# A change to a kernel

A Trainium2 kernel in Tile. Each change is traced through the code before it is run; then its result is given, and at the end why.

## The inputs

From the reference program:

~~~python
D_MODEL = 1024
BATCH = 1
SEQ = 512
DEPTH = 1
N_MIXERS = 4
CHUNK = 64
CONV_K = 5
PLE_DIM = 256
GDN_QK_HEADS = 8
GDN_V_HEADS = 16
GDN_HEAD_DIM = 128
GDN_KEY_WIDTH = GDN_QK_HEADS * GDN_HEAD_DIM
GDN_VAL_WIDTH = GDN_V_HEADS * GDN_HEAD_DIM
GDN_CONV_CH = 2 * GDN_KEY_WIDTH + GDN_VAL_WIDTH
GDN_IN = GDN_CONV_CH + GDN_VAL_WIDTH + 4 * GDN_V_HEADS
M2_D_INNER = 2 * D_MODEL
M2_HEAD_DIM = 64
M2_HEADS = M2_D_INNER // M2_HEAD_DIM
M2_GROUPS = 4
M2_HEADS_PER_GROUP = M2_HEADS // M2_GROUPS
M2_STATE = 128
M2_CONV_CH = M2_D_INNER + 2 * M2_GROUPS * M2_STATE
M2_IN = M2_D_INNER + M2_CONV_CH + 2 * M2_HEADS
HG_EXPAND = 128
HG_HEADS = D_MODEL // HG_EXPAND
HG_WIDTH = HG_HEADS * HG_EXPAND
HG_IN = 5 * HG_WIDTH
GLA_HEADS = 4
GLA_KEY_WIDTH = D_MODEL // 2
GLA_VAL_WIDTH = D_MODEL
GLA_K = GLA_KEY_WIDTH // GLA_HEADS
GLA_V = GLA_VAL_WIDTH // GLA_HEADS
GLA_GATE_RANK = 16
GLA_GATE_TEMP = 16.0
GLA_IN = 2 * GLA_KEY_WIDTH + 2 * GLA_VAL_WIDTH + 2 * GLA_GATE_RANK
~~~

## The kernel

This version passes the check below. Parts that the changes do not touch are left out, as marked.

~~~python
from contextlib import ExitStack
import concourse.bass as bass
import concourse.tile as tile
from concourse import mybir
from concourse._compat import with_exitstack
F32 = mybir.dt.float32
F32R = mybir.dt.float32r
BF16 = mybir.dt.bfloat16
I32 = mybir.dt.int32
AF = mybir.ActivationFunctionType
OP = mybir.AluOpType
AX = mybir.AxisListType
PSUM = bass.MemoryType.PSUM
P = 128
S = 512
D = 1024
KT = 8
NC_ = 4
NH = 16
NP = 8
ALPHA = 2.0 ** 0.25
EPS = 1e-6
LN_EPS = 1e-5
NEG = -1.0e30
NZ = (6, 5, 5, 0)
OVQ = 3
# ... lines 27 to 32 stand in the diff
ORD = 2
GE = "V"
BKK = 2
BK = 6
BW = 3
BKQ = 2
BSOL = 1
@with_exitstack
def program(ctx: ExitStack, tc: tile.TileContext, a: dict, out: bass.AP, dbg=None):
    nc = tc.nc
# ... lines 43 to 62 stand in the diff
    wk = tr.enter_context(tc.tile_pool(name="wk", bufs=2, side="right"))
    dramp = ctx.enter_context(tc.tile_pool(name="dramp", bufs=1, space=bass.MemoryType.DRAM))
    ab_pool = tl.enter_context(tc.tile_pool(name="ab_pool", bufs=2, side="left"))
    sol = tl.enter_context(tc.tile_pool(name="sol", bufs=1, side="left"))
    xr2 = [ab_pool.tile([P, 4, S], F32, name="E") for _ in range(2)]
    xh = big.tile([P, KT, S], F32R, name="xh")
    xl = big.tile([P, KT, S], F32R, name="xl")
    wab = wp.tile([P, KT, 64], F32, name="wr", bufs=2)
    nc.sync.dma_start(wab, a["w_ab"])
    pab = psum.tile([P, NC_, 64], F32, name="pmisc", bufs=1)
    for kt in range(KT):
        xr = xr2[kt // 4][:, kt % 4]
        nc.sync.dma_start(xr, a["xT"][:, kt, :])
        A.activation(xh[:, kt], xr, AF.Copy)
        V.tensor_tensor(xl[:, kt], xr, xh[:, kt].bitcast(F32), op=OP.subtract)
        for c in range(NC_):
            T.matmul(pab[:, c, :], xr[:, c * P:(c + 1) * P], wab[:, kt, :],
                     start=(kt == 0 and c == 0), stop=(kt == KT - 1), skip_group_check=True)
    sm = tr.enter_context(tc.tile_pool(name="sm", bufs=1, side="right"))
    def sq(n, shape=(P, NC_, 32)):
        return sm.tile(list(shape), F32, name=n)
# ... lines 84 to 87 left out
    V.tensor_scalar(beta, beta, 1.0, None, op0=OP.add)
    V.reciprocal(beta, beta)
    tmp4 = wk.tile([P, 4, NC_, 32], F32, name="zs")
    e1, u1, d1, m1 = (tmp4[:, i] for i in range(4))
    A.activation(e1, ax, AF.Abs)
    A.activation(e1, e1, AF.Exp, scale=-1.0)
    V.tensor_scalar(u1, e1, 1.0, None, op0=OP.add)
# ... lines 95 to 97 left out
    V.tensor_scalar(m1, d1, 0.0, None, op0=OP.is_equal)
# ... lines 99 to 103 left out
    V.tensor_scalar(ax, ax, 0.0, None, op0=OP.max)
# ... lines 105 to 112 left out
    pg = psum.tile([P, 3, NC_, 32], F32, name="pmisc", bufs=1)
# ... lines 114 to 122 left out
    ptg = psum.tile([32, NC_, P], F32, name="pmisc", bufs=1)
# ... lines 124 to 156 left out
    def project(src, parts, gate=None):
        ps = psum.tile([P, S], F32, name="pin")
# ... lines 159 to 180 left out
        A.activation(y, ps, AF.Copy, scale=cvw[:, m, 2:3])
# ... lines 182 to 186 left out
    def do_k(p, gate=None):
        ps = inproj(8 + p, gate)
        kcm[p] = hd.tile([P, S], F32, name="kcm", bufs=BK)
        conv_silu(ps, 8 + p, kcm[p])
        pt = psum.tile([P, NC_, P], F32, name="pmisc", bufs=1)
# ... lines 192 to 198 left out
        pk = psum.tile([P, NC_, P], F32, name="pmisc", bufs=1)
# ... lines 200 to 204 left out
    def do_q(p, gate=None):
        ps = inproj(p, gate)
        qcm[p] = hd.tile([P, S], F32, name="qcm", bufs=BK)
        conv_silu(ps, p, qcm[p])
        pt = psum.tile([P, NC_, P], F32, name="pmisc", bufs=1)
# ... lines 210 to 214 left out
        pk = psum.tile([P, NC_, P], F32, name="pmisc", bufs=1)
# ... lines 216 to 220 left out
    def do_v(h, gate=None):
        ps = inproj(16 + h, gate)
        vc = wk.tile([P, S], F32, name="vc", bufs=1)
        conv_silu(ps, 16 + h, vc)
        pt = psum.tile([P, NC_, P], F32, name="pmisc", bufs=1)
# ... lines 226 to 231 left out
    def norms(qt):
        ps = slice(2 * qt, 2 * qt + 2)
# ... lines 234 to 249 left out
        G.tensor_tensor(Nc, Nc, negb.to_broadcast([P, 32, 32]), op=OP.add)
# ... lines 251 to 280 left out
    def lay(qt, X):
# ... lines 282 to 291 left out
        def back(d, w, s, q):
            b = s.start // 32
            src = Tc[q].rearrange("p (h c w) i -> p w c h i", h=4, c=4)[:, w]
# ... lines 295 to 303 left out
    def build(qt, hf, Ec, T32, T64):
# ... lines 305 to 325 left out
        def back(d, w, s, q):
            src = Ec[q].rearrange("p (h c w) i -> p w c h i", h=4, c=4)[:, w, c0[d]:c0[d] + 2]
# ... lines 328 to 332 left out
        pq = psum.tile([P, 16, 32], F32, name="ps1")
# ... lines 334 to 340 left out
        for d in range(2):
            ds = slice(8 * d, 8 * d + 8)
# ... lines 343 to 345 left out
        pe = psum.tile([P, 16, 32], F32, name="ps2")
        pt = psum.tile([P, 16, 32], F32, name="ps1")
# ... lines 348 to 354 left out
        for d in range(2):
            ds = slice(8 * d, 8 * d + 8)
# ... lines 357 to 364 left out
        pq = psum.tile([P, 8, 64], F32, name="ps1")
# ... lines 366 to 370 left out
        A.activation(Q, pq, AF.Copy, scale=-1.0)
        pe = psum.tile([P, 8, 64], F32, name="ps2")
# ... lines 373 to 396 left out
                        p1 = psum.tile([P, 2, 2, P], F32, name="ps1")
# ... lines 398 to 411 left out
                    p2 = psum.tile([P, 2, P], F32, name="ps2")
# ... lines 413 to 421 left out
                        p4 = psum.tile([P, 2, P], F32, name="ps2")
# ... lines 423 to 431 left out
                    p3 = psum.tile([P, 2, P], F32, name="ps3", bufs=1)
# ... lines 433 to 441 left out
    def finish(p, sink=None):
# ... lines 443 to 451 left out
        f = wk.tile([P, NC_, 2], F32, name="ff")
        V.scalar_tensor_tensor(f, ms, 1.0 / P, rq2.to_broadcast([P, NC_, 2]), op0=OP.mult, op1=OP.mult)
        V.tensor_scalar(f, f, EPS, None, op0=OP.add)
        V.reciprocal(f, f)
        V.tensor_tensor(f, f, rq2.to_broadcast([P, NC_, 2]), op=OP.mult)
        A.activation(f, f, AF.Sqrt)
        G.tensor_tensor(oa, oa, f[:, :, :, None].to_broadcast([P, NC_, 2, P]), op=OP.mult)
        for e in range(2):
            h = 2 * p + e
            pt = psum.tile([P, NC_, P], F32, name="pmisc", bufs=1)
# ... lines 462 to 468 left out
            else:
                oh, ol = sink[e]
                A.activation(oh, zs, AF.Copy)
                V.tensor_tensor(ol, zs, oh.bitcast(F32), op=OP.subtract)
    def do_z(h, gate=None):
        ps = inproj(32 + h, gate)
# ... lines 475 to 513 left out
    for qt in range(4):
# ... lines 515 to 536 left out
        if qt == 3:
# ... lines 538 to 540 left out
            for n in ("kcm", "qcm", "ktm"):
                ov.append(tuple(hd.tile([P, S], F32R, name=n, bufs=BK) for _ in range(2)))
            o2 = hd.tile([P, 2, S], F32R, name="nv", bufs=3)
            ov.append((o2[:, 0], o2[:, 1]))
            for h, (oh, ol) in enumerate(ov):
                o = wk.tile([P, S], F32, name="zs")
                nc.sync.dma_start(o, oz_dram[h])
                A.activation(oh, o, AF.Copy)
                V.tensor_tensor(ol, o, oh.bitcast(F32), op=OP.subtract)
            for m in range(8):
                ps = project(a["w_out"][m], ov)
                yc = wk.tile([P, S], F32, name="cv")
                A.activation(yc, ps, AF.Copy)
                pt = psum.tile([P, NC_, P], F32, name="pin")
                for c in range(NC_):
                    T.transpose(pt[:, c], yc[:, c * P:(c + 1) * P], ident)
                xm = wk.tile([P, NC_, P], F32, name="zs")
                nc.sync.dma_start(xm, a["x"][:, :, m * P:(m + 1) * P])
                V.scalar_tensor_tensor(xm, xm, ALPHA, pt, op0=OP.mult, op1=OP.add)
# ... lines 560 to 576 stand in the diff
    woh = p1.tile([P, 4, D], F32R, name="woh")
    wol = p1.tile([P, 4, D], F32R, name="wol")
    for h in range(4):
        for n in range(2):
            ns = slice(512 * n, 512 * n + 512)
            wr = p1.tile([P, 512], F32, name="wor", bufs=2)
            last_in.append(nc.sync.dma_start(wr, a["w_out2"][h][:, ns]))
            A.activation(woh[:, h, ns], wr, AF.Copy)
            V.tensor_tensor(wol[:, h, ns], wr, woh[:, h, ns].bitcast(F32), op=OP.subtract)
    for p in (6, 7):
        finish(p, [(oh4[:, 2 * (p - 6) + e], ol4[:, 2 * (p - 6) + e]) for e in range(2)])
    tr.close()
    rA = ExitStack()
    ringA = rA.enter_context(tc.tile_pool(name="ringA", bufs=RA, side="right", reuse_waits="tile"))
# ... lines 591 to 610 stand in the diff
    last_in.append(nc.sync.dma_start(lng, a["ln"][:, 0:2].to_broadcast([P, 2, D])))
    wr = rx.tile([P, KT, 36], F32, name="wr")
# ... lines 613 to 621 stand in the diff
                    T.matmul(ps[n], l[:, h, c * P:(c + 1) * P], r[:, h, 512 * n:512 * n + 512],
                             start=(h == 0 and k == 0), stop=(h == 3 and k == 2))
        for n in range(2):
            V.tensor_tensor(x1[:, c, 512 * n:512 * n + 512], x1[:, c, 512 * n:512 * n + 512], ps[n], op=OP.add)
# ... lines 626 to 632 stand in the diff
            A.activation(xT[:, 4 * n:4 * n + 4], pt, AF.Copy)
        for kt in range(KT):
            T.matmul(plg[:, c], xT[:, kt], wr[:, kt], start=(kt == 0), stop=(kt == KT - 1),
                     skip_group_check=True)
# ... lines 637 to 642 stand in the diff
    rxs.close()
    def rtile(shape, name, dt=F32, pool=None):
        return (pool or rt).tile([P] + list(shape), dt, name=name)
    lg = rtile((NC_, 36), "lg")
    V.tensor_tensor(lg, plg, br.to_broadcast([P, NC_, 36]), op=OP.add)
    gl = lg[:, :, 0:4]
    elog = lg[:, :, 4:36].rearrange("p c (g e) -> p c e g", g=4)
    IO32 = IO256[:, 0:32]
    def first_max(src, n, nm):
        mx = rtile((NC_, 1), "mx" + nm)
        V.tensor_reduce(mx[:, :, 0], src, axis=AX.X, op=OP.max)
        oh = rtile((NC_, n), "oh" + nm)
        V.tensor_tensor(oh, src, mx.to_broadcast([P, NC_, n]), op=OP.is_equal)
        V.tensor_tensor(oh, oh, DESC[:, None, 8 - n:8].to_broadcast([P, NC_, n]), op=OP.mult)
        km = rtile((NC_, 1), "km" + nm)
        V.tensor_reduce(km[:, :, 0], oh, axis=AX.X, op=OP.max)
        V.tensor_tensor(oh, oh, km.to_broadcast([P, NC_, n]), op=OP.is_equal)
        return mx, oh
# ... lines 661 to 664 left out
    V.tensor_reduce(el, et, axis=AX.X, op=OP.add)
    m1, oh1 = first_max(el, 8, "1")
    V.scalar_tensor_tensor(el, oh1, -3.0e38, el, op0=OP.mult, op1=OP.add)
    m2, oh2 = first_max(el, 8, "2")
    OH = rtile((2, NC_, 32), "OH")
    for k, o in enumerate((oh1, oh2)):
        V.tensor_tensor(OH[:, k].rearrange("p c (g e) -> p c g e", g=4),
                        ohg[:, :, :, None].to_broadcast([P, NC_, 4, 8]),
                        o[:, :, None, :].to_broadcast([P, NC_, 4, 8]), op=OP.mult)
    ohs = rtile((NC_, 32), "ohs", BF16)
    V.tensor_add(ohs, OH[:, 0], OH[:, 1])
# ... lines 676 to 682 stand in the diff
        for cc in range(c):
            T.matmul(prk[:, c], cb[:, 1], ohs[:, cc], start=(cc == 0), stop=False, skip_group_check=True)
        T.matmul(prk[:, c], cb[:, 0], ohs[:, c], start=(c == 0), stop=True, skip_group_check=True)
    cnt = rtile((1, 32), "cnt")
    V.tensor_copy(cnt, prk[:, NC_:])
    ci = rtile((1, 32), "ci", I32)
    V.tensor_scalar(ci, prk[:, NC_:], 1.0, -1.0, op0=OP.max, op1=OP.add)
    V.tensor_scalar(ci, ci, 5, None, op0=OP.arith_shift_right)
# ... lines 691 to 695 left out
    def of_token(tab, nm, tmp):
        r = rtile((2, NC_), nm)
        V.tensor_tensor(tmp, OH, tab[:, None].to_broadcast([P, 2, NC_, 32]), op=OP.mult)
        V.tensor_reduce(r, tmp, axis=AX.X, op=OP.add)
# ... lines 700 to 723 left out
    V.scalar_tensor_tensor(sel, b_, 3.0, tpre, op0=OP.add, op1=OP.add)
    dsel = rtile((2, NC_), "dsel")
    V.tensor_sub(dsel, tg, sel)
    V.scalar_tensor_tensor(dsel, b_, 0.0, dsel, op0=OP.is_equal, op1=OP.mult)
    V.tensor_add(sel, sel, dsel)
    main = rtile((2, NC_), "main")
    V.tensor_scalar(main, sel, 8.0, None, op0=OP.is_lt)
    sl = rtile((2, NC_), "sl")
    V.scalar_tensor_tensor(sl, sel, 32.0, u_, op0=OP.mult, op1=OP.add)
    gid = rtile((2, NC_), "gid")
    V.scalar_tensor_tensor(gid, tq, 256.0, sl, op0=OP.mult, op1=OP.add)
    V.scalar_tensor_tensor(gid, gid, 1.0, main, op0=OP.add, op1=OP.mult)
    sq_ = per.tile([P, 8, 8], F32, name="sq_")
    V.tensor_tensor(sq_, gid.rearrange("p k c -> p (k c)")[:, None, :].to_broadcast([P, 8, 8]),
                    Q1[:, :, None].to_broadcast([P, 8, 8]), op=OP.subtract)
    jf = rtile((8, 4, 3), "jf")
    V.tensor_tensor(jf, IO32[:, None, 0:4, None].to_broadcast([P, 8, 4, 3]),
                    pre[:, 0].rearrange("p (g q) -> p q g", g=4)[:, :, None, 1:4].to_broadcast([P, 8, 4, 3]),
                    op=OP.is_ge)
    jr = rtile((8, 4), "jr")
    V.tensor_reduce(jr, jf, axis=AX.X, op=OP.add)
    jsel = per.tile([P, 8, 4], I32, name="jsel")
    V.tensor_copy(jsel, jr)
    cw = rtile((2, NC_), "cw", pool=per)
    ge = rtile((NC_, 4), "ge")
    V.tensor_tensor(ge, gl, gm.to_broadcast([P, NC_, 4]), op=OP.subtract)
    e2 = rtile((NC_, 1), "e2")
    V.tensor_sub(e2, m2, m1)
    A.activation(ge, ge, AF.Exp)
    A.activation(e2, e2, AF.Exp)
    gp = rtile((NC_, 1), "gp")
    V.tensor_reduce(gp[:, :, 0], ge, axis=AX.X, op=OP.add)
    den = rtile((NC_, 1), "den")
# ... lines 757 to 783 stand in the diff
        sec = rtile((2, NC_), "sec")
        V.tensor_scalar(sec, sel, 4.0, None, op0=OP.is_ge)
        s128 = rtile((2, NC_), "s128")
        V.scalar_tensor_tensor(s128, sec, -128.0, sl, op0=OP.mult, op1=OP.add)
        col = rtile((2, NC_), "col")
        V.scalar_tensor_tensor(col, tq, 2.0, sec, op0=OP.mult, op1=OP.add)
        V.scalar_tensor_tensor(col, col, 1.0, main, op0=OP.add, op1=OP.mult)
        V.tensor_scalar(col, col, -1.0, None, op0=OP.add)
        hot = rtile((8, P), "hot", BF16)
        V.tensor_tensor(hot, IO256[:, None, 0:P].to_broadcast([P, 8, P]),
                        flat(s128)[:, :, None].to_broadcast([P, 8, P]), op=OP.is_equal)
# ... lines 795 to 801 stand in the diff
        V.tensor_scalar(lim, pre, -32.0, 160.0, op0=OP.mult, op1=OP.add)
        V.tensor_scalar(lim, lim, 32.0, None, op0=OP.max)
        nb = rtile((1, 32), "nb")
        V.tensor_sub(nb, cnt, lim)
        nbi = rtile((1, 32), "nbi", I32)
        V.tensor_scalar(nbi, nb, 0.0, 127.0, op0=OP.max, op1=OP.add)
        V.tensor_scalar(nbi, nbi, 7, None, op0=OP.arith_shift_right)
# ... lines 809 to 815 left out
            V.tensor_add(d_[:, :, o:], s_[:, :, o:], s_[:, :, :32 - o])
        inc = cum[:, 1]
        exc = rtile((1, 32), "exc")
# ... lines 819 to 827 stand in the diff
        ef = rtile((NL,), "ef")
        V.tensor_reduce(ef, le, axis=AX.X, op=OP.add)
        ei = rtile((NL,), "ei", I32)
        V.tensor_copy(ei, ef)
        elist = per.tile([P, 2, NL], I32, name="elist")
        V.tensor_scalar(elist[:, 0], ei, 7, None, op0=OP.bitwise_and)
        V.tensor_scalar(elist[:, 1], ei, 3, None, op0=OP.arith_shift_right)
# ... lines 835 to 837 left out
        oi = rtile((2, 2, NC_), "oi", I32)
        V.tensor_copy(oi[:, 0], tlim)
        V.tensor_scalar(oi[:, 1], oi[:, 0], 127, None, op0=OP.bitwise_and)
        V.tensor_scalar(oi[:, 0], oi[:, 0], 7, None, op0=OP.arith_shift_right)
# ... lines 842 to 845 left out
        hot = rtile((8, P), "hot", BF16)
        V.tensor_tensor(hot, IO256[:, None, 0:P].to_broadcast([P, 8, P]),
                        flat(of[:, 1])[:, :, None].to_broadcast([P, 8, P]), op=OP.is_equal)
        cols = rtile((8, 16), "cols")
        V.tensor_tensor(cols, IO32[:, None, 0:16].to_broadcast([P, 8, 16]),
                        flat(texc)[:, :, None].to_broadcast([P, 8, 16]), op=OP.is_equal)
        return ntot, elist, table(hot, cols, "o")
    pj_d = dramp.tile([P, NC_, D], F32, name="pjd")
    with tc.tile_pool(name="pjp", bufs=1, side="left", reuse_waits="tile") as pjp:
        pT = pjp.tile([P, 2, S], F32, name="pT")
        nc.sync.dma_start(pT, a["pT"])
        wpj = pjp.tile([P, 2, D], F32, name="wpj")
        nc.sync.dma_start(wpj, a["pe_p"])
# ... lines 859 to 885 stand in the diff
                    for n, x_ in enumerate((x1h, x1l)):
                        T.matmul(pt[:, i], x_[:, c, ks], At[:, c], start=(i == 0 and c == 0 and n == 0),
# ... lines 888 to 898 stand in the diff
        return ws
    def quad(ps, l, w, first, last):
# ... lines 901 to 919 stand in the diff
        if q == 0 and kt == 0:
            for j in last_in:
                after(i, j)
        return w
    def load_dn(q, n, f):
# ... lines 925 to 953 stand in the diff
                    kt = 4 * k4 + k
# ... lines 955 to 1051 stand in the diff
    x = f["x"][0]
    w = f["gdn_w_in"][0]
    t = np.ascontiguousarray
    i = np.arange(P)
    z = np.zeros((P, P), np.float32)
    cst = np.stack([np.where(m, np.float32(1), np.float32(0)) for m in (
        i[:, None] == i, i[:, None] <= i, i[:, None] < i, i[:, None] >= i, i[:, None] > i,
        z == 0)], axis=1).astype(np.float32)
    r = {
        "cst": t(cst),
        "xT": t(x.T.reshape(KT, P, S).transpose(1, 0, 2)),
        "w_in": t(w[:, :6144].reshape(KT, P, 48, P).transpose(2, 1, 0, 3)),
        "w_ab": t(w[:, 6144:].reshape(KT, P, 64).transpose(1, 0, 2)),
        "conv_w": t(f["gdn_conv_w"][0].reshape(5, 32, P).transpose(2, 1, 0)),
        "a_log": t(f["gdn_a_log"][0].reshape(1, 32)),
        "dt_bias": t(f["gdn_dt_bias"][0].reshape(1, 32)),
        "x": t(x.reshape(NC_, P, D).transpose(1, 0, 2)),
# ... lines 1069 to 1075 stand in the diff
                 .reshape(P, 8, 3).astype(np.float32)),
        "w_rt": t(np.concatenate([f["moe_w_group"][0], f["moe_w_router"][0]], axis=1)
                  .reshape(KT, P, 36).transpose(1, 0, 2)),
        "b_rt": t(np.concatenate([f["moe_b_group"][0], f["moe_b_router"][0]])[None, None]),
        "w_gu": t(np.concatenate([f["moe_w_gate"][0].reshape(4, 8, KT, P, 256),
                                  f["moe_w_up"][0].reshape(4, 8, KT, P, 256)], axis=4).transpose(1, 2, 3, 0, 4)),
        "w_dn": t(f["moe_w_down"][0].reshape(4, 8, 2, P, 2, 512).transpose(1, 2, 4, 3, 0, 5)),
        "pe_g": t(f["pe_w_gate"][0].reshape(KT, P, D)),
        "pT": t(f["p"][0, 0].T.reshape(2, P, S).transpose(1, 0, 2)),
        "pe_p": t(f["pe_w_proj"][0].reshape(2, P, D).transpose(1, 0, 2)),
# ... lines 1086 to 1101 left out
~~~

## The check

Each version is built for the chip and then run in the instruction-level simulator with its race detector on. The run must end, and the outputs must be finite and agree with the reference within bounds. A version can fail by a data race, a semaphore race, a deadlock, NaN or inf, wrong values, a read of memory that it has not written, or a refusal by the build. The simulator fills memory that was never written with NaN and refuses most reads of bytes that still belong to an earlier tile. Tile gives a tile its slot at its first write; tiles of one tag take their slots in the order in which the code first writes them, while other ready work may be reordered; a deadlock over slots is found when the kernel is built.

## Change 1, to the kernel above

~~~diff
--- before.py
+++ after.py
@@ -27,6 +27,8 @@
 RA = 8
 RB = 4
 WS = 3
+KQ = 4
+YB = 1
 HSOLVE = 0
 HBUILD = 0
 HSTEP = 500
@@ -43,20 +45,24 @@
     V, A, G, T = nc.vector, nc.scalar, nc.gpsimd, nc.tensor
     consts = ctx.enter_context(tc.tile_pool(name="consts", bufs=1, side="left"))
     psum = ctx.enter_context(tc.tile_pool(name="psum", bufs=2, space=PSUM))
+    def PT(shape, tag):
+        return psum.tile(shape, F32, name=tag, bufs=1 if tag in ("pmisc", "ps3") else 2)
+    ENG = mybir.EngineType
+    tl, tr = ExitStack(), ExitStack()
     cst = consts.tile([P, 6, P], F32, name="cst")
     nc.sync.dma_start(cst, a["cst"])
     ident, UI, US, LI, LS, ones = (cst[:, i, :] for i in range(6))
-    cvw = consts.tile([P, 32, 5], F32, name="cvw")
+    c1 = tl.enter_context(tc.tile_pool(name="c1", bufs=1, side="left"))
+    cvw = c1.tile([P, 32, 5], F32, name="cvw")
     nc.sync.dma_start(cvw, a["conv_w"])
-    gdnv = consts.tile([P, 2, 32], F32, name="gdnv")
+    gdnv = c1.tile([P, 2, 32], F32, name="gdnv")
     nc.sync.dma_start(gdnv[:, 0], a["a_log"].to_broadcast([P, 32]))
     nc.sync.dma_start(gdnv[:, 1], a["dt_bias"].to_broadcast([P, 32]))
-    nw = consts.tile([P, 1], F32, name="nw")
+    nw = c1.tile([P, 1], F32, name="nw")
     nc.sync.dma_start(nw, a["norm_w"])
-    negm = consts.tile([P, 2, P], F32, name="negm")
+    negm = c1.tile([P, 2, P], F32, name="negm")
     V.tensor_scalar(negm[:, 0], LS, NEG, None, op0=OP.mult)
     V.tensor_scalar(negm[:, 1], US, NEG, None, op0=OP.mult)
-    tl, tr = ExitStack(), ExitStack()
     big = tl.enter_context(tc.tile_pool(name="big", bufs=1, side="left"))
     wp = tl.enter_context(tc.tile_pool(name="wp", bufs=4, side="left"))
     hd = tr.enter_context(tc.tile_pool(name="hd", bufs=4, side="right"))
@@ -560,17 +566,16 @@
                 nc.sync.dma_start(xacc_d[:, :, m * P:(m + 1) * P], xm)
     tl.close()
     per = ctx.enter_context(tc.tile_pool(name="per", bufs=1, side="left", reuse_waits="tile"))
-    e0, e1 = ExitStack(), ExitStack()
-    p0 = e0.enter_context(tc.tile_pool(name="p0", bufs=1, side="left", reuse_waits="tile"))
+    e1 = ExitStack()
     p1 = e1.enter_context(tc.tile_pool(name="p1", bufs=1, side="left", reuse_waits="tile"))
     x1h = per.tile([P, NC_, D], F32R, name="x1h")
     x1l = per.tile([P, NC_, D], F32R, name="x1l")
-    ROW = per.tile([P, 272], F32, name="ROW")
-    nc.sync.dma_start(ROW, a["rows"].to_broadcast([P, 272]))
-    DESC, Q1, IO256 = ROW[:, 0:8], ROW[:, 8:16], ROW[:, 16:272]
+    ROW = per.tile([P, 528], F32, name="ROW")
+    nc.sync.dma_start(ROW, a["rows"].to_broadcast([P, 528]))
+    DESC, Q1, IO256, IO512 = ROW[:, 0:8], ROW[:, 8:16], ROW[:, 16:272], ROW[:, 16:528]
     VAL = per.tile([P, 8, 3], F32, name="VAL")
     nc.sync.dma_start(VAL, a["val"])
-    x1 = p0.tile([P, NC_, D], F32, name="x1")
+    x1 = per.tile([P, NC_, D], F32, name="x1")
     last_in = [nc.sync.dma_start(x1, xacc_d)]
     oh4 = p1.tile([P, 4, S], F32R, name="oh4")
     ol4 = p1.tile([P, 4, S], F32R, name="ol4")
@@ -591,20 +596,22 @@
     rts = ExitStack()
     rt = rts.enter_context(tc.tile_pool(name="rt", bufs=1, side="right", reuse_waits="tile"))
     x1d = dramp.tile([S, D], F32, name="x1d")
-    yd = dramp.tile([2 * S, D], F32, name="yd")
     def layernorm(dst, src, gb, pool):
         bs = pool.tile([P, 2, 6], F32, name="bs", bufs=2)
         for j in range(2):
             V.bn_stats(bs[:, j], src[:, j * 512:(j + 1) * 512])
         mv = pool.tile([P, 2], F32, name="mv", bufs=2)
         V.bn_aggr(mv, bs)
-        rs = pool.tile([P, 2], F32, name="rs", bufs=2)
-        V.tensor_scalar(rs[:, 0:1], mv[:, 1:2], LN_EPS, None, op0=OP.add)
-        V.reciprocal(rs[:, 0:1], rs[:, 0:1])
-        A.activation(rs[:, 0:1], rs[:, 0:1], AF.Sqrt)
-        V.tensor_scalar(rs[:, 1:2], mv[:, 0:1], -1.0, None, op0=OP.mult)
-        V.scalar_tensor_tensor(dst, src, rs[:, 1:2], gb[:, 0], op0=OP.add, op1=OP.mult)
-        V.scalar_tensor_tensor(dst, dst, rs[:, 0:1], gb[:, 1], op0=OP.mult, op1=OP.add)
+        x, y, t = (pool.tile([P, 1], F32, name=n, bufs=2) for n in ("lx", "ly", "lt"))
+        V.tensor_scalar(x, mv[:, 1:2], LN_EPS, None, op0=OP.add)
+        V.tensor_scalar(t.bitcast(I32), x.bitcast(I32), 1, None, op0=OP.arith_shift_right)
+        V.tensor_scalar(y.bitcast(I32), t.bitcast(I32), -1.0, float(0x5F3759DF), op0=OP.mult, op1=OP.add)
+        V.tensor_scalar(x, x, -0.5, None, op0=OP.mult)
+        for _ in range(3):
+            V.scalar_tensor_tensor(t, y, x, y, op0=OP.mult, op1=OP.mult)
+            V.scalar_tensor_tensor(y, t, 1.5, y, op0=OP.add, op1=OP.mult)
+        V.scalar_tensor_tensor(dst, src, mv[:, 0:1], gb[:, 0], op0=OP.subtract, op1=OP.mult)
+        V.scalar_tensor_tensor(dst, dst, y, gb[:, 1], op0=OP.mult, op1=OP.add)
     rxs = ExitStack()
     rx = rxs.enter_context(tc.tile_pool(name="rx", bufs=1, side="right", reuse_waits="tile"))
     lng = rx.tile([P, 2, D], F32, name="lng")
@@ -613,9 +620,9 @@
     nc.sync.dma_start(wr, a["w_rt"])
     br = rt.tile([P, 1, 36], F32, name="br")
     nc.sync.dma_start(br, a["b_rt"].to_broadcast([P, 1, 36]))
-    plg = psum.tile([P, NC_, 36], F32, name="ps2")
+    plg = PT([P, NC_, 36], "ps2")
     for i, c in enumerate((1, 2, 0, 3)):
-        ps = [psum.tile([P, 512], F32, name="ps1" if i % 2 else "pin") for _ in range(2)]
+        ps = [PT([P, 512], "ps1" if i % 2 else "pin") for _ in range(2)]
         for h in range(4):
             for n in range(2):
                 for k, (l, r) in enumerate(((oh4, woh), (oh4, wol), (ol4, woh))):
@@ -626,7 +633,7 @@
         layernorm(x1[:, c], x1[:, c], lng, rx)
         xT = rx.tile([P, KT, P], F32, name="xT", bufs=2)
         for n in range(2):
-            pt = psum.tile([P, 4, P], F32, name="pmisc", bufs=1)
+            pt = PT([P, 4, P], "pmisc")
             for k in range(4):
                 kt = 4 * n + k
                 T.transpose(pt[:, k], x1[:, c, kt * P:(kt + 1) * P], ident)
@@ -637,6 +644,7 @@
         A.activation(x1h[:, c], x1[:, c], AF.Copy)
         G.tensor_tensor(x1l[:, c], x1[:, c], x1h[:, c].bitcast(F32), op=OP.subtract)
         nc.sync.dma_start(x1d[c * P:(c + 1) * P, :], x1[:, c])
+        A.activation(x1[:, c], x1[:, c], AF.Copy, scale=ALPHA)
     if dbg is not None and "x1" in dbg:
         nc.sync.dma_start(dbg["x1"], x1)
     e1.close()
@@ -676,7 +684,7 @@
     cb = rtile((2, P), "cb", BF16)
     V.tensor_copy(cb[:, 0], US)
     V.tensor_copy(cb[:, 1], ones)
-    prk = psum.tile([P, NC_ + 1, 32], F32, name="ps2")
+    prk = PT([P, NC_ + 1, 32], "ps2")
     for c in range(NC_):
         T.matmul(prk[:, NC_], cb[:, 1], ohs[:, c], start=(c == 0), stop=(c == NC_ - 1), skip_group_check=True)
     for c in range(NC_):
@@ -757,27 +765,34 @@
     V.scalar_tensor_tensor(den, e2, 1.0, gp, op0=OP.add, op1=OP.mult)
     V.reciprocal(cw[:, 0], den[:, :, 0])
     V.tensor_mul(cw[:, 1], cw[:, 0], e2[:, :, 0])
+    def quad_weights():
+        c8 = rtile((2, 8, 8), "c8")
+        V.tensor_scalar(c8[:, 0], sq_, 0.0, None, op0=OP.is_ge)
+        V.scalar_tensor_tensor(c8[:, 0], sq_, 256.0, c8[:, 0], op0=OP.is_lt, op1=OP.mult)
+        V.tensor_tensor(c8[:, 1], c8[:, 0], cw.rearrange("p k c -> p (k c)")[:, None, :].to_broadcast([P, 8, 8]),
+                        op=OP.mult)
+        V.tensor_add(cq, c8[:, 1, :, 0:4], c8[:, 1, :, 4:8])
+    cq = per.tile([P, 8, NC_], F32, name="cq")
     def table(hot, cols, nm):
         B3 = rtile((8, 3, 16), "B3", BF16)
         V.tensor_tensor(B3, cols[:, :, None, :].to_broadcast([P, 8, 3, 16]),
                         VAL[:, :, :, None].to_broadcast([P, 8, 3, 16]), op=OP.mult)
-        ip = psum.tile([P, 3, 16], F32, name="ps2")
+        ip = PT([P, 3, 16], "ps2")
         for n in range(8):
             T.matmul(ip, hot[:, n], B3[:, n], start=(n == 0), stop=(n == 7))
         pln = rtile((3, 16), "pln")
         V.tensor_copy(pln, ip)
-        gf = rtile((16,), "gf")
+        gf = per.tile([P, 16], F32, name="gf" + nm)
         V.scalar_tensor_tensor(gf, pln[:, 1], 128.0, pln[:, 0], op0=OP.mult, op1=OP.add)
-        if nm == "o":
-            gi = per.tile([P, 16], I32, name="gidx")
-            V.tensor_copy(gi, gf)
+        gi = per.tile([P, 16], I32, name="gi" + nm)
+        V.tensor_copy(gi, gf)
         yf = rtile((16,), "yf")
         V.tensor_scalar(yf, pln[:, 2], 0.0, None, op0=OP.is_equal)
-        V.scalar_tensor_tensor(gf, pln[:, 2], 512.0, gf, op0=OP.mult, op1=OP.add)
         V.scalar_tensor_tensor(gf, yf, 1.0e5, gf, op0=OP.mult, op1=OP.add)
-        yi = per.tile([P, 16], I32, name="yidx" + nm)
-        V.tensor_scalar(yi, gf, -512.0, None, op0=OP.add)
-        return (gi if nm == "o" else None), yi
+        if nm == "o":
+            V.tensor_scalar(pln[:, 2], pln[:, 2], -1.0, 0.0, op0=OP.add, op1=OP.max)
+            V.scalar_tensor_tensor(gf, pln[:, 2], 512.0, gf, op0=OP.mult, op1=OP.add)
+        return gi, gf
     def flat(t):
         return t.rearrange("p k c -> p (k c)")
     def table_main():
@@ -795,7 +810,7 @@
         cols = rtile((8, 16), "cols")
         V.tensor_tensor(cols, IO32[:, None, 0:16].to_broadcast([P, 8, 16]),
                         flat(col)[:, :, None].to_broadcast([P, 8, 16]), op=OP.is_equal)
-        return table(hot, cols, "m")[1]
+        return table(hot, cols, "m")
     NL = 16
     def table_over():
         lim = rtile((1, 32), "lim")
@@ -819,9 +834,9 @@
         V.tensor_sub(exc, inc, nb)
         ntot = per.tile([P, 1], I32, name="ntot")
         V.tensor_copy(ntot, inc[:, 0, 31:32])
-        le = rtile((NL, 32), "le", BF16)
+        le = ek.tile([P, NL, 32], BF16, name="h")
         V.tensor_tensor(le, IO32[:, :NL, None].to_broadcast([P, NL, 32]), exc.to_broadcast([P, NL, 32]), op=OP.is_ge)
-        l2 = rtile((NL, 32), "l2", BF16)
+        l2 = ek.tile([P, NL, 32], BF16, name="h")
         V.tensor_tensor(l2, IO32[:, :NL, None].to_broadcast([P, NL, 32]), inc.to_broadcast([P, NL, 32]), op=OP.is_lt)
         V.tensor_mul(le, le, l2)
         V.tensor_tensor(le, le, IO32[:, None, :].to_broadcast([P, NL, 32]), op=OP.mult)
@@ -859,27 +874,28 @@
         for c in range(NC_):
             pj = pjp.tile([P, D], F32, name="pj", bufs=2)
             for n in range(2):
-                ps = psum.tile([P, 512], F32, name="pin")
+                ps = PT([P, 512], "pin")
                 for f in range(2):
                     T.matmul(ps, pT[:, f, c * P:(c + 1) * P], wpj[:, f, 512 * n:512 * n + 512],
                              start=(f == 0), stop=(f == 1))
-                A.activation(pj[:, 512 * n:512 * n + 512], ps, AF.Copy)
+                A.activation(pj[:, 512 * n:512 * n + 512], ps, AF.Copy, scale=0.5)
             nc.sync.dma_start(pj_d[:, c], pj)
-    e0.close()
+    z = x1
     t2 = ExitStack()
     ringB = t2.enter_context(tc.tile_pool(name="ringB", bufs=RB, side="left", reuse_waits="tile"))
     ek = t2.enter_context(tc.tile_pool(name="ek", bufs=2, side="left", reuse_waits="tile"))
-    ET = mybir.EngineType
-    ROLE = (ET.DVE, ET.DVE, ET.DVE, ET.Activation)
-    def select(q):
+    ROLE = (ENG.DVE, ENG.DVE, ENG.DVE, ENG.Activation)
+    def one_hot(q):
         At = ek.tile([P, NC_, 256], F32R, name="At", bufs=1)
         for c in range(NC_):
-            a0 = ek.tile([P, 256], F32, name="a0", bufs=1)
+            a0 = ek.tile([P, 256], F32, name="h")
             V.tensor_scalar(a0, IO256, sq_[:, q, c:c + 1], None, op0=OP.is_equal)
             V.scalar_tensor_tensor(At[:, c], IO256, sq_[:, q, 4 + c:5 + c], a0, op0=OP.is_equal, op1=OP.add)
+        return At
+    def select(At):
         xgT = ek.tile([P, KT, 256], F32, name="xgT")
         for k2 in range(4):
-            pt = psum.tile([P, 2, 256], F32, name="pmisc", bufs=1)
+            pt = PT([P, 2, 256], "pmisc")
             for i in range(2):
                 ks = slice((2 * k2 + i) * P, (2 * k2 + i + 1) * P)
                 for c in range(NC_):
@@ -888,11 +904,24 @@
                                  stop=(c == NC_ - 1 and n == 1), skip_group_check=True)
             A.activation(xgT[:, 2 * k2:2 * k2 + 2], pt, AF.Copy)
         return xgT
+    def fetch(q, xg):
+        for t in range(2):
+            nc.gpsimd.indirect_dma_start(out=xg[:, t], out_offset=None, in_=x1d[:, :],
+                                         in_offset=bass.IndirectOffsetOnAxis(ap=gim[:, 2 * q + t:2 * q + t + 1], axis=0))
+    def fetched(xg):
+        xgT = ek.tile([P, KT, 256], F32, name="xgT")
+        for k2 in range(4):
+            pt = PT([P, 2, 256], "pmisc")
+            for i in range(2):
+                for t in range(2):
+                    T.transpose(pt[:, i, t * P:(t + 1) * P], xg[:, t, (2 * k2 + i) * P:(2 * k2 + i + 1) * P], ident)
+            A.activation(xgT[:, 2 * k2:2 * k2 + 2], pt, AF.Copy)
+        return xgT
     def stage(w, js):
         ws = ek.tile([P, 4, 512], F32, name="ws", bufs=WS)
         for p in range(4):
             src = w[:, bass.ds(js[p], 1)]
-            if ROLE[p] == ET.DVE:
+            if ROLE[p] == ENG.DVE:
                 V.tensor_copy(ws[:, p:p + 1], src)
             else:
                 A.activation(ws[:, p:p + 1], src, AF.Copy)
@@ -901,19 +930,20 @@
         for j in range(4):
             T.matmul(ps[32 * j:32 * j + 32], l[:, 32 * j:32 * j + 32], w[:, j], start=first, stop=last,
                      skip_group_check=True)
-    def hidden(pg, pool):
-        h = pool.tile([P, 256], F32, name="h")
+    def quad_js(q):
+        return [nc.values_load(jsel[0:1, q, p:p + 1], engines=[ROLE[p]], min_val=0, max_val=3) for p in range(4)]
+    def act(pg):
+        h = ek.tile([P, 256], F32, name="h")
         A.activation(h, pg[:, 0:256], AF.Silu)
         V.tensor_mul(h, h, pg[:, 256:512])
-        pt = psum.tile([P, 2, P], F32, name="pmisc", bufs=1)
+        return h
+    def flip_h(h):
+        pt = PT([P, 2, P], "pmisc")
         for f in range(2):
             T.transpose(pt[:, f], h[:, f * P:(f + 1) * P], ident)
-        hT = pool.tile([P, 2, P], F32, name="hT", bufs=4)
+        hT = ek.tile([P, 2, P], F32, name="hT", bufs=4)
         V.tensor_copy(hT, pt)
         return hT
-    def scatter(y, iy):
-        nc.gpsimd.indirect_dma_start(out=yd[:, :], out_offset=bass.IndirectOffsetOnAxis(ap=iy, axis=0),
-                                     in_=y, in_offset=None, bounds_check=2 * S - 1, oob_is_err=False)
     def load_gu(q, kt):
         w = ringA.tile([P, 4, 512], F32, name="w")
         i = nc.sync.dma_start(w, a["w_gu"][q, kt])
@@ -925,29 +955,65 @@
         w = ringB.tile([P, 4, 512], F32, name="w")
         nc.sync.dma_start(w, a["w_dn"][q, f, n])
         return w
-    NF = [(n, f) for n in range(2) for f in range(2)]
-    gu = [load_gu(0, kt) for kt in range(KT)]
-    dn = {nf: load_dn(0, *nf) for nf in NF}
-    xgT = select(0)
-    yidx = table_main()
+    def up(q, xgT, js):
+        pg = [PT([P, 512], "ps1" if q % 2 else "pin") for _ in range(2)]
+        for kt in range(KT):
+            quad(pg[0], xgT[:, kt, 0:P], gu[kt], kt == 0, kt == KT - 1)
+            quad(pg[1], xgT[:, kt, P:2 * P], stage(gu[kt], js), kt == 0, kt == KT - 1)
+            if q < 7:
+                gu[kt] = load_gu(q + 1, kt)
+        return pg
+    def slots(q):
+        oh = e2.tile([P, 2, 512], F32R, name="oh", bufs=1)
+        for t in range(2):
+            V.tensor_scalar(oh[:, t], IO512, gfm[:, 2 * q + t:2 * q + t + 1], None, op0=OP.is_equal)
+        return oh
+    def down(q, hT, js):
+        ys = []
+        for n in range(2):
+            py = [PT([P, 512], "ps2") for _ in range(2)]
+            for f in range(2):
+                w = dn[n, f]
+                quad(py[0], hT[0][:, f], w, f == 0, f == 1)
+                quad(py[1], hT[1][:, f], stage(w, js), f == 0, f == 1)
+                if q < 7:
+                    dn[n, f] = load_dn(q + 1, n, f)
+            y = e2.tile([P, 2, 2, 512], F32R, name="y", bufs=YB)
+            for t in range(2):
+                A.activation(y[:, t, 0], py[t], AF.Copy)
+                V.tensor_tensor(y[:, t, 1], py[t], y[:, t, 0].bitcast(F32), op=OP.subtract)
+            ys.append(y)
+        return ys
+    def combine(oh, y, c, tag):
+        pc = PT([P, 512], tag)
+        for t in range(2):
+            for i in range(2):
+                T.matmul(pc, oh[:, t, c * P:(c + 1) * P], y[:, t, i], start=(t + i == 0), stop=(t + i == 2))
+        return pc
+    def add(q, c, n, pc):
+        ns = slice(512 * n, 512 * n + 512)
+        V.scalar_tensor_tensor(z[:, c, ns], pc, cq[:, q, c:c + 1], z[:, c, ns], op0=OP.mult, op1=OP.add)
     def overflow():
         nv_ = nc.values_load(ntot[0:1, 0:1], min_val=0, max_val=NL)
         with tc.For_i(0, nv_, 1) as i:
             q = nc.values_load(elist[0:1, 0, bass.ds(i, 1)], min_val=0, max_val=7)
             j = nc.values_load(elist[0:1, 1, bass.ds(i, 1)], min_val=0, max_val=3)
-            ii = per.tile([P, 2], I32, name="ii")
-            V.tensor_copy(ii[:, 0:1], gidx[:, bass.ds(i, 1)])
-            V.tensor_copy(ii[:, 1:2], oidx[:, bass.ds(i, 1)])
-            xg = ek.tile([P, D], F32, name="y")
+            ii = per.tile([P, 1], I32, name="ii")
+            V.tensor_copy(ii, gio[:, bass.ds(i, 1)])
+            ff = per.tile([P, 2], F32, name="ff")
+            V.tensor_copy(ff[:, 0:1], gfo[:, bass.ds(i, 1)])
+            V.tensor_scalar(ff[:, 1:2], ff[:, 0:1], -512.0, None, op0=OP.add)
+            xy = e2.tile([P, 2, D], F32, name="y", bufs=YB)
+            xg, y = xy[:, 0], xy[:, 1]
             nc.gpsimd.indirect_dma_start(out=xg, out_offset=None, in_=x1d[:, :],
-                                         in_offset=bass.IndirectOffsetOnAxis(ap=ii[:, 0:1], axis=0))
+                                         in_offset=bass.IndirectOffsetOnAxis(ap=ii, axis=0))
             xt = ek.tile([P, 4, 512], F32, name="ws", bufs=WS)
             for n in range(2):
-                pt = psum.tile([P, 4, P], F32, name="pmisc", bufs=1)
+                pt = PT([P, 4, P], "pmisc")
                 for k in range(4):
                     T.transpose(pt[:, k], xg[:, (4 * n + k) * P:(4 * n + k + 1) * P], ident)
                 A.activation(xt[:, n].rearrange("p (k t) -> p k t", k=4), pt, AF.Copy)
-            pg = psum.tile([P, 512], F32, name="ps2")
+            pg = PT([P, 512], "ps2")
             for k4 in range(2):
                 w = ek.tile([P, 4, 512], F32, name="ws", bufs=WS)
                 for k in range(4):
@@ -955,97 +1021,164 @@
                     nc.sync.dma_start(w[:, k:k + 1], a["w_gu"][bass.ds(q, 1), kt, :, bass.ds(j, 1)]
                                       .rearrange("o p j f -> (o p) j f"))
                     T.matmul(pg, xt[:, k4, k * P:(k + 1) * P], w[:, k], start=(kt == 0), stop=(kt == KT - 1))
-            hT = hidden(pg, ek)
-            y = ek.tile([P, D], F32, name="y")
+            hT = flip_h(act(pg))
             w = ek.tile([P, 4, 512], F32, name="ws", bufs=WS)
             for n in range(2):
-                py = psum.tile([P, 512], F32, name="ps2")
+                py = PT([P, 512], "ps2")
                 for f in range(2):
                     k = 2 * n + f
                     nc.sync.dma_start(w[:, k:k + 1], a["w_dn"][bass.ds(q, 1), f, n, :, bass.ds(j, 1)]
                                       .rearrange("o p j f -> (o p) j f"))
                     T.matmul(py, hT[:, f], w[:, k], start=(f == 0), stop=(f == 1))
                 (A.copy if n else V.tensor_copy)(y[:, 512 * n:512 * n + 512], py)
-            scatter(y, ii[:, 1:2])
-    for q in range(8):
-        js = [nc.values_load(jsel[0:1, q, p:p + 1], engines=[ROLE[p]], min_val=0, max_val=3) for p in range(4)]
-        pg = [psum.tile([P, 512], F32, name="ps1" if q % 2 else "pin") for _ in range(2)]
-        for kt in range(KT):
-            quad(pg[0], xgT[:, kt, 0:P], gu[kt], kt == 0, kt == KT - 1)
-            quad(pg[1], xgT[:, kt, P:2 * P], stage(gu[kt], js), kt == 0, kt == KT - 1)
-            if q < 7:
-                gu[kt] = load_gu(q + 1, kt)
-        if q < 7:
-            xgT = select(q + 1)
+            oh = e2.tile([P, 2, 512], F32, name="oh", bufs=1)
+            for k in range(2):
+                V.tensor_scalar(oh[:, k], IO512, ff[:, k:k + 1], None, op0=OP.is_equal)
+            for c in range(NC_):
+                for n in range(2):
+                    ns = slice(512 * n, 512 * n + 512)
+                    for k in range(2):
+                        pc = PT([P, 512], "ps2")
+                        T.matmul(pc, oh[:, k, c * P:(c + 1) * P], y[:, ns], start=True, stop=True)
+                        V.scalar_tensor_tensor(z[:, c, ns], pc, cw[:, k, c:c + 1], z[:, c, ns], op0=OP.mult,
+                                               op1=OP.add)
+    NF = [(n, f) for n in range(2) for f in range(2)]
+    gu = [load_gu(0, kt) for kt in range(KT)]
+    dn = {nf: load_dn(0, *nf) for nf in NF}
+    xgT = select(one_hot(0))
+    gim, gfm = table_main()
+    quad_weights()
+    for q in range(6):
+        js = quad_js(q)
+        if q:
+            oh = slots(q)
+        pg = up(q, xgT, js)
+        if q + 1 < KQ:
+            xgT = select(one_hot(q + 1))
+        else:
+            if q + 1 == KQ:
+                m1 = per.tile([P, NC_, D], F32, name="x1h")
+                m2 = per.tile([P, NC_, D], F32, name="x1l")
+                fetch(q + 1, m1[:, 0:2])
+                fetch(q + 2, m1[:, 2:4])
+                xp = 0
+            xgT = fetched(m1[:, 2 * xp:2 * xp + 2])
+            if q + 3 < 8:
+                fetch(q + 3, m1[:, 2 * xp:2 * xp + 2])
+            xp = 1 - xp
         if q == 0:
-            ntot, elist, (gidx, oidx) = table_over()
+            ntot, elist, (gio, gfo) = table_over()
             rts.close()
-        hT = [hidden(p, ek) for p in pg]
-        if q == 7:
-            rA.close()
-            pw = ctx.enter_context(tc.tile_pool(name="pw", bufs=1, side="right", reuse_waits="tile"))
-            wgh = pw.tile([P, KT, D], F32R, name="wgh")
-            wgl = pw.tile([P, KT, D], F32R, name="wgl")
-            for kt in range(KT):
-                w = pw.tile([P, D], F32, name="wgr", bufs=2)
-                nc.sync.dma_start(w, a["pe_g"][kt])
-                A.activation(wgh[:, kt], w, AF.Copy)
-                V.tensor_tensor(wgl[:, kt], w, wgh[:, kt].bitcast(F32), op=OP.subtract)
-        y = [ek.tile([P, D], F32, name="y") for _ in range(2)]
-        for n in range(2):
-            py = [psum.tile([P, 512], F32, name="ps2") for _ in range(2)]
-            for f in range(2):
-                w = dn[n, f]
-                quad(py[0], hT[0][:, f], w, f == 0, f == 1)
-                quad(py[1], hT[1][:, f], stage(w, js), f == 0, f == 1)
-                if q < 7:
-                    dn[n, f] = load_dn(q + 1, n, f)
-            for t in range(2):
-                (A.copy if t else V.tensor_copy)(y[t][:, 512 * n:512 * n + 512], py[t])
-        for t in range(2):
-            scatter(y[t], yidx[:, 2 * q + t:2 * q + t + 1])
+            e2 = t2.enter_context(tc.tile_pool(name="e2", bufs=1, side="left", reuse_waits="tile"))
+            oh = slots(0)
+        hT = [flip_h(act(p)) for p in pg]
+        for n, y in enumerate(down(q, hT, js)):
+            for c in range(NC_):
+                add(q, c, n, combine(oh, y, c, "ps1" if q % 2 else "pin"))
         if q == OVQ:
             overflow()
+    js6, js7 = quad_js(6), quad_js(7)
+    man = tc.manual_schedule(engines={ENG.PE, ENG.DVE, ENG.Activation, ENG.Pool, ENG.SP})
+    man.__enter__()
+    oh = slots(6)
+    pg = up(6, xgT, js6)
+    h = [act(p) for p in pg]
+    xgT = fetched(m1[:, 2 * xp:2 * xp + 2])
+    hT = [flip_h(x) for x in h]
+    ys = down(6, hT, js6)
+    lng2, wgr = m2[:, 0:2], [m2[:, 2], m2[:, 3]] + [m1[:, 2 * (1 - xp) + i] for i in range(2)]
+    nc.sync.dma_start(lng2, a["ln"][:, 2:4].to_broadcast([P, 2, D]))
+    for n, y in enumerate(ys):
+        for c in range(NC_):
+            add(6, c, n, combine(oh, y, c, "pin"))
+    oh = slots(7)
+    pg = up(7, xgT, js7)
+    h = [act(p) for p in pg]
+    hT = [flip_h(x) for x in h]
+    wh_, wl_ = ([ringA.tile([P, 2, D], F32R, name="w") for _ in range(4)] for _ in range(2))
+    wgh, wgl = ([w[:, i] for w in ws for i in range(2)] for ws in (wh_, wl_))
+    def load_wg(kt):
+        nc.sync.dma_start(wgr[kt % 4], a["pe_g"][kt])
+    def split_wg(kt, e=None):
+        A.activation(wgh[kt], wgr[kt % 4], AF.Copy)
+        if e:
+            e.tensor_tensor(wgl[kt], wgr[kt % 4], wgh[kt].bitcast(F32), op=OP.subtract)
+    def split_v(kt):
+        V.tensor_tensor(wgl[kt], wgr[kt % 4], wgh[kt].bitcast(F32), op=OP.subtract)
+    def flip(c):
+        r = []
+        for n in range(2):
+            pt = PT([P, 4, P], "ps3" if n else "pmisc")
+            for k in range(4):
+                T.transpose(pt[:, k], z[:, c, (4 * n + k) * P:(4 * n + k + 1) * P], ident)
+            r.append(pt)
+        return r
+    def flip_split(c, r):
+        for n in range(2):
+            ks = slice(4 * n, 4 * n + 4)
+            A.activation(xs[c % 2][:, 0, ks], r[n], AF.Copy)
+            V.tensor_tensor(xs[c % 2][:, 1, ks], r[n], xs[c % 2][:, 0, ks].bitcast(F32), op=OP.subtract)
+    def gate_mm(c, pg, n, kt):
+        h, l = xs[c % 2][:, 0], xs[c % 2][:, 1]
+        for m, (x_, w_) in enumerate(((h, wgh), (h, wgl), (l, wgh))):
+            T.matmul(pg[n], x_[:, kt], w_[kt][:, 512 * n:512 * n + 512], start=(kt == 0 and m == 0),
+                     stop=(kt == KT - 1 and m == 2))
+    def gate_out(c, n, pg, e):
+        ns = slice(512 * n, 512 * n + 512)
+        sg = sgs[:, (2 * c + n) % 4]
+        A.activation(sg, pg[n], AF.Tanh, scale=0.5)
+        e.scalar_tensor_tensor(sg, sg, 1.0, pj[c // 2][:, c % 2, ns], op0=OP.add, op1=OP.mult)
+        e.tensor_tensor(z[:, c, ns], z[:, c, ns], sg, op=OP.add)
+        nc.sync.dma_start(out[c * P:(c + 1) * P, ns], z[:, c, ns])
+    for kt in range(4):
+        load_wg(kt)
+    ys = down(7, hT, js7)
+    xs = [ringB.tile([P, 2, KT, P], F32R, name="w") for _ in range(2)]
+    pj = [ringB.tile([P, 2, D], F32, name="w") for _ in range(2)]
+    sgs = ek.tile([P, 4, 512], F32, name="ws", bufs=WS)
+    pc = [combine(oh, ys[n], 0, "pin") for n in range(2)]
+    split_wg(0, G)
+    split_wg(1, G)
+    for n in range(2):
+        add(7, 0, n, pc[n])
+    split_wg(2)
+    split_wg(3, G)
+    layernorm(z[:, 0], z[:, 0], lng2, per)
+    split_v(2)
+    for kt in range(4, KT):
+        load_wg(kt)
+    for i in range(2):
+        nc.sync.dma_start(pj[i], pj_d[:, 2 * i:2 * i + 2])
+    pc = [combine(oh, ys[n], 1, "pin") for n in range(2)]
+    r = flip(0)
+    flip_split(0, r)
+    split_wg(4)
+    split_v(4)
+    split_wg(5, G)
+    split_wg(6)
+    split_v(6)
+    split_wg(7, G)
+    for c in range(NC_):
+        pg = [PT([P, 512], "ps2" if c % 2 else "ps1") for _ in range(2)]
+        order = [(n, kt) for n in range(2) for kt in range(KT)] if c else [(n, kt) for kt in range(KT) for n in range(2)]
+        for i, (n, kt) in enumerate(order):
+            gate_mm(c, pg, n, kt)
+            if i == 1 and c < 3:
+                if c:
+                    pc = [combine(oh, ys[m], c + 1, "pin") for m in range(2)]
+                for m in range(2):
+                    add(7, c + 1, m, pc[m])
+                layernorm(z[:, c + 1], z[:, c + 1], lng2, per)
+            if i == 7 and c:
+                gate_out(c, 0, pg, V if c == 3 else G)
+            if i == 13 and c < 3:
+                r = flip(c + 1)
+                flip_split(c + 1, r)
+        for n in range(1 if c else 0, 2):
+            gate_out(c, n, pg, V if c == 3 else G)
+    man.__exit__(None, None, None)
+    rA.close()
     t2.close()
-    pq_ = ctx.enter_context(tc.tile_pool(name="pq", bufs=1, side="left", reuse_waits="tile"))
-    lng2 = pq_.tile([P, 2, D], F32, name="lng")
-    nc.sync.dma_start(lng2, a["ln"][:, 2:4].to_broadcast([P, 2, D]))
-    pj = pq_.tile([P, NC_, D], F32, name="pj")
-    nc.sync.dma_start(pj, pj_d)
-    xr = pq_.tile([P, NC_, D], F32, name="xr")
-    for c in range(NC_):
-        G.tensor_tensor(xr[:, c], x1h[:, c].bitcast(F32), x1l[:, c].bitcast(F32), op=OP.add)
-    pp = ctx.enter_context(tc.tile_pool(name="pp", bufs=2, side="left", reuse_waits="tile"))
-    for c in range(NC_):
-        ys = pp.tile([P, 2, D], F32, name="ys")
-        for k in range(2):
-            nc.sync.dma_start(ys[:, k], yd[k * S + c * P:k * S + (c + 1) * P, :])
-        x2 = pp.tile([P, D], F32, name="x2")
-        V.tensor_scalar(x2, xr[:, c], ALPHA, None, op0=OP.mult)
-        for k in range(2):
-            V.scalar_tensor_tensor(x2, ys[:, k], cw[:, k, c:c + 1], x2, op0=OP.mult, op1=OP.add)
-        layernorm(x2, x2, lng2, pp)
-        xh2 = pp.tile([P, KT, P], F32R, name="xh2")
-        xl2 = pp.tile([P, KT, P], F32R, name="xl2")
-        for n in range(2):
-            pt = psum.tile([P, 4, P], F32, name="pmisc", bufs=1)
-            for k in range(4):
-                T.transpose(pt[:, k], x2[:, (4 * n + k) * P:(4 * n + k + 1) * P], ident)
-            ks = slice(4 * n, 4 * n + 4)
-            A.activation(xh2[:, ks], pt, AF.Copy)
-            V.tensor_tensor(xl2[:, ks], pt, xh2[:, ks].bitcast(F32), op=OP.subtract)
-        for n in range(2):
-            ns = slice(512 * n, 512 * n + 512)
-            pg = psum.tile([P, 512], F32, name="pin")
-            for kt in range(KT):
-                for m, (l, r) in enumerate(((xh2, wgh), (xh2, wgl), (xl2, wgh))):
-                    T.matmul(pg, l[:, kt], r[:, kt, ns], start=(kt == 0 and m == 0),
-                             stop=(kt == KT - 1 and m == 2))
-            sg = pp.tile([P, 512], F32, name="sg")
-            A.activation(sg, pg, AF.Sigmoid)
-            V.tensor_mul(sg, sg, pj[:, c, ns])
-            V.tensor_add(x2[:, ns], x2[:, ns], sg)
-        nc.sync.dma_start(out[c * P:(c + 1) * P, :], x2)
 def host_inputs(inputs):
     import numpy as np
     f = {k: np.asarray(v) for k, v in inputs.items()}
@@ -1069,7 +1202,7 @@
         "w_out": t(f["gdn_w_out"][0][:1536].reshape(12, P, 8, P).transpose(2, 1, 0, 3)),
         "w_out2": t(f["gdn_w_out"][0][1536:].reshape(4, P, D)),
         "ln": t(np.stack([f["ln_g"][0, 0], f["ln_b"][0, 0], f["ln_g"][0, 1], f["ln_b"][0, 1]])[None]),
-        "rows": t(np.concatenate([np.arange(8, 0, -1), 1 + 256 * np.arange(8), np.arange(256)])
+        "rows": t(np.concatenate([np.arange(8, 0, -1), 1 + 256 * np.arange(8), np.arange(512)])
                   .astype(np.float32)[None]),
         "val": t(np.stack(np.broadcast_arrays(i[:, None, None], np.arange(NC_)[None, None],
                                               1 + np.arange(2)[None, :, None]), axis=3)
~~~

### Trace

1. The diff, hunk by hunk.
 - Constants: `KQ = 4` and `YB = 1` are new.
 - `PT` wraps PSUM tiles: one slot for "pmisc" and "ps3", two for other tags. `cvw`, `gdnv`, `nw`, `negm` move to pool `c1`, in stack `tl`.
 - `p0` goes and `x1` moves to `per`. `ROW` grows to 528 columns, with `IO512`.
 - `yd` goes. `layernorm` uses an integer seed and three Newton steps. `x1` is scaled by ALPHA after the store to `x1d`.
 - `quad_weights` and `cq` are new. `table` returns `gi` and `gf`. `le` and `l2` use the `ek` tag "h".
 - `pj` is scaled by 0.5. `one_hot`/`select` split. `fetch` and `fetched` are new.
 - `up`, `slots`, `down`, `combine`, `add` replace the scatter. Tag "y" has `bufs=YB`.
 - Overflow adds into `z` directly.
 - Quads 6 and 7 and the tail run under `manual_schedule`. The host's rows become `np.arange(512)`.

2. ROW width: 8 + 8 + 512 = 528, and `ROW[:, 16:528]` is 512 wide. Host and kernel agree.

3. Do `cvw`, `nw` and `negm` still live when read? `c1` closes with `tl.close()`. `finish` for p 6 and 7 runs afterwards, and its lines 462 to 468, which may read `nw`, are left out. The printed lines do not decide this.

4. Seed: 0x5F3759DF minus half the bits, done in fp32. The Trainium skill (VectorE: DVE Perf Modes) says integers are exact only below 2^24, so the seed is off by tens of units in bits weighing 2^-23, a relative error near 1e-5. Each step computes `y*(1.5 - 0.5*x*y*y)`; three steps bring it to fp32 level. The first operation is `(y*x)*y`, with x = -0.5(var+eps), and the second is `(t+1.5)*y`. Correct.

5. Does `cq` double a weight? `w_gu` is transposed to (8, KT, P, 4, 512), so q is the expert within a group and j the group. The two picks of a token come from `el` of one group and differ in e, hence in q. Each quad therefore holds a token at most once. `cq[:, q, c]` is the sum over k with one nonzero term. Closed.

6. Empty slots: `yf` adds 1e5 to `gf`, so `IO512` never matches. `gi` is copied before that and is 0, a legal row of `x1d`. For "o", k = 2 gives `gf` + 512, and `ff[:, 1:2]` subtracts 512; k = 1 stays in 0..511. Both comparisons select the right token.

7. Prefetch buffers.
 - q = 2: `select(one_hot(3))` is the last reader of `x1h` and `x1l`.
 - q = 3: `m1` takes tag "x1h", of equal size (16384 bytes). Quads 4 and 5 go into halves 0 and 1. `fetched` reads half 0, then quad 6 is fetched into it; xp = 1.
 - q = 4: half 1 (quad 5) is read, quad 7 is fetched into it; xp = 0.
 - q = 5: half 0 (quad 6) is read; xp = 1.
 - The manual part reads half 1 for quad 7. `wgr` uses `m1[:, 0]` and `m1[:, 1]`, half 0, already read.
 The order holds.

8. Names: `e2` is first a tile in `rt`, read into `cw[:, 1]` before `e2` becomes a pool. At q = 0 `slots` is skipped by `if q:` and called only after the pool opens. Closed.

9. Space once `e2` is open.
 - `consts` 3072; `per` 49152 + 2112 + 96 and about 1300 of small tiles.
 - `ringB` 32768. `ek` 4096 + 2048 + 16384 + 24576 + 4096 = 51200. `e2` 4096 + 8192.
 - `ringA` 65536.
 The sum is about 217,500 bytes. The Trainium skill (SBUF — State Buffer) gives 224 KiB active and about 208 KiB (212,992) usable after the DMA scratch. The sum lies between the two, some 4.5 KB above the approximate lower figure. What the builder reserves is not printed, so a refusal remains possible but is not shown.

10. Tag "y" in quads 0 to 5. `down` creates y0, then y1, with one slot. Can y1's first write proceed? It needs the release of y0, whose last reader is `combine(oh, y0, 3, ...)`. Those combines use "pin" or "ps1" slots freed by `add`, and neither the combines for n = 0 nor their adds read y1. The scheduler may move them ahead of the y1 writes, which stand earlier in the code. The "ps2" slots for n = 1 need only the y0 copies. These quads can progress.

11. Quad 6 in written order. PE finishes `quad` for n = 1 and runs combines c = 0 and c = 1 on y0, filling both "pin" slots. Combine c = 2 needs `add(6, 0, 0, ...)` on V. V's written order first has `V.tensor_tensor(y[:, t, 1], ...)` for y1, which needs `A.activation(y[:, t, 0], ...)` for y1, which needs y0 released, which needs combine c = 3. With V, A and PE in the manual set this is a cycle, if the manual block holds written order. That meaning is inferred from its name, so a test independent of it is wanted.

12. Quad 7 without that assumption. `ys = down(7, hT, js7)` returns y0 and y1 from the one slot. Then
 `pc = [combine(oh, ys[n], 0, "pin") for n in range(2)]`
 and later `combine(oh, ys[n], 1, "pin")` and `combine(oh, ys[m], c + 1, "pin")`.
 The "pin" tiles in written order read y0 c0, y1 c0, y0 c1, y1 c1, and so on to y0 c3, y1 c3. Tiles of one tag are first written in code order. The third tile, y0 c1, is therefore first written after the second, y1 c0.
 - y1 c0 needs y1 written.
 - y1 needs the slot of y0.
 - y0 is released only after its last reader, the combine for c = 3.
 - That combine stands behind y1 c0 in the "pin" order.
 The loop closes on every schedule.

13. Could the two `y` calls be separate slots? Both use `name="y"` and `bufs=YB`, so one tag of one slot. Does anything free y0 early? `y[:, t, i]` of y0 is read for all four c, and nothing copies it out. Nothing breaks the cycle.

14. Remaining places, briefly. `ws` holds `sgs` after the last `stage`, three slots. `wh_` and `wl_` take all eight `ringA` slots, free after `up(7)`. `xs` and `pj` take all four `ringB` slots, free after `down(7)`. Tag "h" has two slots and two live tiles. In `gate_out` the halves of `sgs` rotate over four. No second cycle appears.

15. Weighing. The one certain fault is the single slot of "y" against two tiles that quad 7 keeps live until the last chunk; quad 6 stalls earlier if the manual block keeps written order. A slot deadlock is found when the kernel is built. A space refusal is the rival, since the total exceeds the approximate usable figure. The forecast is a deadlock over the slot of "y".

Verdict before the run: it deadlocks (chance of passing: 4 in 100).

### Result

The version was refused by the build.

~~~text
ValueError: I-10944: Engine Pool is invalid for TensorScalarPtr instruction. Must be DVE. A scalar_tensor_tensor runs only on the Vector engine (DVE), and the compiler refuses the program. Use nc.vector.scalar_tensor_tensor
  line 1232, in kernel: program(tc, aps, out)
  line 1178, in program: gate_out(c, n, pg, V if c == 3 else G)
  line 1130, in gate_out: e.scalar_tensor_tensor(sg, sg, 1.0, pj[c // 2][:, c % 2, ns], op0=OP.add, op1=OP.mult)
~~~

## Why change 1 failed

Another version passed the same check. Against the failing version:

~~~diff
--- before.py
+++ after.py
@@ -878,7 +878,7 @@
                 for f in range(2):
                     T.matmul(ps, pT[:, f, c * P:(c + 1) * P], wpj[:, f, 512 * n:512 * n + 512],
                              start=(f == 0), stop=(f == 1))
-                A.activation(pj[:, 512 * n:512 * n + 512], ps, AF.Copy, scale=0.5)
+                A.activation(pj[:, 512 * n:512 * n + 512], ps, AF.Copy)
             nc.sync.dma_start(pj_d[:, c], pj)
     z = x1
     t2 = ExitStack()
@@ -978,7 +978,8 @@
                 quad(py[1], hT[1][:, f], stage(w, js), f == 0, f == 1)
                 if q < 7:
                     dn[n, f] = load_dn(q + 1, n, f)
-            y = e2.tile([P, 2, 2, 512], F32R, name="y", bufs=YB)
+            y = (ek.tile([P, 2, 2, 512], F32R, name="xgT") if q > 5 and n else
+                 e2.tile([P, 2, 2, 512], F32R, name="y", bufs=YB))
             for t in range(2):
                 A.activation(y[:, t, 0], py[t], AF.Copy)
                 V.tensor_tensor(y[:, t, 1], py[t], y[:, t, 0].bitcast(F32), op=OP.subtract)
@@ -1126,8 +1127,8 @@
     def gate_out(c, n, pg, e):
         ns = slice(512 * n, 512 * n + 512)
         sg = sgs[:, (2 * c + n) % 4]
-        A.activation(sg, pg[n], AF.Tanh, scale=0.5)
-        e.scalar_tensor_tensor(sg, sg, 1.0, pj[c // 2][:, c % 2, ns], op0=OP.add, op1=OP.mult)
+        A.activation(sg, pg[n], AF.Sigmoid)
+        e.tensor_tensor(sg, sg, pj[c // 2][:, c % 2, ns], op=OP.mult)
         e.tensor_tensor(z[:, c, ns], z[:, c, ns], sg, op=OP.add)
         nc.sync.dma_start(out[c * P:(c + 1) * P, ns], z[:, c, ns])
     for kt in range(4):
~~~

The rule comes from the message: "A scalar_tensor_tensor runs only on the Vector engine (DVE)".

`gate_out` takes its engine as argument `e`, and the tail calls it with `V if c == 3 else G`. In it stands `e.scalar_tensor_tensor(sg, sg, 1.0, pj[c // 2][:, c % 2, ns], op0=OP.add, op1=OP.mult)`. The message names no chunk. By the loop, c = 0 skips the `if i == 7 and c:` call, so the first call is the one after the inner loop, with c = 0, n = 0 and `e` = `G`. The builder refuses that instruction while it traces `program`.

The three-operand form was needed because the change writes the sigmoid as (tanh(x/2) + 1) times half the projection. The repair uses `AF.Sigmoid` and `e.tensor_tensor(sg, sg, pj[c // 2][:, c % 2, ns], op=OP.mult)`, a plain product, and drops `scale=0.5` from the projection copy to match. That cures the fault: the value is algebraically the same and no Pool `scalar_tensor_tensor` remains in `gate_out`. In the printed lines of the kernel before the change, `G` issues only `tensor_tensor`.

On a chip. The build refuses this version, so no program exists and nothing reaches a chip.

The trace in hindsight. No step checked the engine of the instructions in `gate_out`. Step 1 leaves the function out, and step 14 names it only for the rotation of `sgs`, taking its operations as legal on `e`. Reading `e.scalar_tensor_tensor` beside `V if c == 3 else G` shows a Pool form used nowhere else in the printed lines.

Steps 12, 13 and 15 forecast a slot deadlock over `name="y", bufs=YB`. The refusal came during tracing, before slots are scheduled, so the deadlock is not run. Its argument still holds on recount, and the passing version lacks that fault: for q above 5 the second tile is `ek.tile([P, 2, 2, 512], F32R, name="xgT")`. Step 15 ranked it first although an instruction refusal is met earlier. Its words "The one certain fault" are false, since the Pool instruction in `gate_out` is a second fault, and it is the one that the build reported.

Step 9's sum recounts to about 217,600 bytes. The repair adds no pool or larger tile and passed the build, so space was no rival.

To carry over. Where a helper takes its engine as a parameter, expand every call and check each instruction in it against every engine passed; `scalar_tensor_tensor` is refused on Pool, and such a refusal comes before any slot deadlock is found.
